# A change to a kernel

A Trainium2 kernel in raw Bass. Each change is traced through the code before it is run; then its result is given, and at the end why.

## The inputs

From the reference program:

~~~python
D_MODEL = 1024
BATCH = 1
SEQ = 256
DEPTH = 2
N_MIXERS = 4
F32 = jnp.float32
ROPE_THETA = 10000.0
DEEPNORM_ALPHA = (2.0 * DEPTH) ** 0.25
DEEPNORM_BETA = (8.0 * DEPTH) ** -0.25
LN_EPS = 1e-5
NEG_INF = -1e30
D_FF = ((8 * D_MODEL + 3 * 256 - 1) // (3 * 256)) * 256
RWKV_HEAD_DIM = 64
RWKV_HEADS = D_MODEL // RWKV_HEAD_DIM
RWKV_LORA_DECAY = 64
RWKV_LORA_ICLR = 64
RWKV_LORA_GATE = 128
RWKV_GN_EPS = 64e-5
GDN_HEAD_DIM = 128
GDN_HEADS = D_MODEL // GDN_HEAD_DIM
GDN_CONV = 4
GDN_CHUNK = 64
GDN_QKV = 3 * GDN_HEADS * GDN_HEAD_DIM
GDN_PROJ = 4 * GDN_HEADS * GDN_HEAD_DIM + 2 * GDN_HEADS
DIFF_HEADS = 8
DIFF_HEAD_DIM = D_MODEL // (2 * DIFF_HEADS)
ATTN_Q_BLOCK = 128
SWA_HEAD_DIM = 64
SWA_Q_HEADS = D_MODEL // SWA_HEAD_DIM
SWA_KV_HEADS = SWA_Q_HEADS // 8
SWA_WINDOW = 128
SWA_QKV = (SWA_Q_HEADS + 2 * SWA_KV_HEADS) * SWA_HEAD_DIM
N_META = 16
BLOCK = 128
SSD_HEADS = 8
SSD_HEAD_DIM = 64
SSD_D = SSD_HEADS * SSD_HEAD_DIM
SSD_GROUPS = 2
SSD_STATE = 64
def setup_inputs(seed=0):
    out = dict(first_inputs(seed))
    for name, value in second_inputs(seed + 1).items():
        if name != "x":
            out[name + "_2"] = value
    return out
def setup_inputs(seed=0):
    import zlib
    import numpy as np
    out = dict(_drawn_inputs(seed))
    spreads = {}
    factors = {'rwkv_w1': 8.0,
     'rwkv_w2': 8.0,
     'rwkv_a0': 5.752,
     'rwkv_k_k': 4.178,
     'rwkv_gn_g': 8.0,
     'rwkv_gn_b': 8.0,
     'gdn_norm_g': 8.0,
     'conv_b_2': 6.205,
     'd_skip_2': 8.0,
     'ssd_norm_g_2': 7.804,
     'fox_f_b_2': 27.984,
     'mla_q_norm_g_2': 8.0,
     'mla_kv_norm_g_2': 8.0}
    for name, (base, spread) in spreads.items():
        noise = np.random.default_rng([zlib.crc32(name.encode()), seed]).standard_normal(out[name].shape)
        drawn = base * np.exp(spread * noise) if base else spread * noise
        out[name] = jnp.asarray(drawn.astype(out[name].dtype))
    for name, factor in factors.items():
        out[name] = (out[name] * factor).astype(out[name].dtype)
    return out
~~~

## The kernel

This version passes the check below. Parts that the changes do not touch are left out, as marked.

~~~python
from contextlib import ExitStack
import numpy as np
import concourse.bass as bass
from concourse import mybir
ALU = mybir.AluOpType
ACT = mybir.ActivationFunctionType
F32 = mybir.dt.float32
F32R = mybir.dt.float32r
AX_X = mybir.AxisListType.X
P = 128
D = 1024
DT = D // P
SEQ = 256
META = 16
TALL = META + SEQ
DEPTH = 2
ALPHA = (2.0 * DEPTH) ** 0.25
FF = 2816
FT = FF // P
BLOCKS = 16
RING = 5
HIGHS = 3
SLOTS = 10
EPS_LN = 1e-5
NEG = -1e30
DECAY_SCALE = float(np.exp(-0.5))
BANKS = 8
PIECES = [(0, 1), (0, 0)] + [(0, q) for q in range(2, 6)] + [(1, q) for q in range(6)]
FIRST = 2
PIECE_SLABS = 4
ADA_SLABS = len(PIECES) * PIECE_SLABS
# ... lines 32 to 37 stand in the diff
        while len(m) % BLOCKS:
            m.append(("pad", 0, 0, 0))
    m += _dense("rwkv_k", 0, 8, 8)
    m += _dense("w1a1", 0, 1, 8)
    m += _dense("w2a2", 0, 8, 1)
    m += _dense("rwkv_r", 0, 8, 8)
    m += _dense("rwkv_v", 0, 8, 8)
    m += _dense("g1", 0, 1, 8)
# ... lines 46 to 71 stand in the diff
                m += _dense("ukv", i, 4, 1)
                m += _dense("mix_out", i, 8, 8)
# ... lines 74 to 77 left out
STAGES = ("ffn", "gdn", "ffn", "ffn", "mixer", "ffn", "ffn", "mixer", "ffn")
STAGE_SLABS = {"ffn": FT * 24 // BLOCKS, "gdn": -(-(1 + 32 * 8) // BLOCKS), "mixer": -(-(1 + 21 * 8) // BLOCKS)}
STAGE_AT = [sum(STAGE_SLABS[x] for x in STAGES[:n]) for n in range(len(STAGES) + 1)]
# ... lines 81 to 84 left out
def param_columns():
    cols, at = {}, 0
    def add(name, n):
        nonlocal at
        cols[name] = at
        at += n
# ... lines 91 to 116 left out
def constants():
    parts, cols, at = [], {}, 0
    def add(name, a):
        nonlocal at
        a = np.asarray(a, np.float32)
        full = np.zeros((P, a.shape[1]), np.float32)
        full[: a.shape[0]] = a
        cols[name] = at
        at += a.shape[1]
        parts.append(full)
# ... lines 127 to 139 left out
        add(f"level{l}", lv[l])
    add("hsel", np.concatenate([(np.arange(16)[None, :] == 2 * j + r // 64) for j in range(8)], 1))
# ... lines 142 to 147 stand in the diff
    add("half", np.stack([i < 64, i >= 64], 1))
# ... lines 149 to 159 left out
        self.sent, self.taken, self.last = {}, {}, None
    def sig(self, sem):
        self.sent[sem] = self.sent.get(sem, 0) + 1
        self.last = (sem, self.sent[sem])
        return sem
    def nth(self, sem, n=1):
        self.taken[sem] = self.taken.get(sem, 0) + n
        return self.taken[sem]
def first_and_second_block(nc, stream, ada, params, consts, xin, cin, meta, out):
# ... lines 169 to 173 left out
    nv, na, ng = nc.vector, nc.scalar, nc.gpsimd
    with ExitStack() as ctx:
        def sb(name, shape):
            return ctx.enter_context(nc.sbuf_tensor(name, shape, F32))
        def sem(name):
            return ctx.enter_context(nc.semaphore(name))
# ... lines 180 to 190 left out
        arena = over("arena", [P, SLOTS, DT, TALL], F32, arena_at)
# ... lines 192 to 198 left out
        one = sb("one", [P, 1])
        acc = sb("acc", [P, 2, D])
# ... lines 201 to 203 left out
        small = sb("small", [P, 3, TALL])
        silu_t = sb("silu_t", [P, 2, TALL])
# ... lines 206 to 210 left out
        cols = sb("cols", [P, 64])
# ... lines 212 to 214 left out
        bank = [ctx.enter_context(nc.psum_tensor(f"bank{b}", [P, 512], F32)) for b in range(BANKS)]
        slab_loaded = [sem(f"slab_loaded{s}") for s in range(RING)]
        slab_used = sem("slab_used")
        inputs_loaded, cond_loaded, consts_loaded = sem("inputs_loaded"), sem("cond_loaded"), sem("consts_loaded")
        ada_loaded = [sem(f"ada_loaded{n}") for n in range(HIGHS)]
        ada_used, first_piece, later_piece = sem("ada_used"), sem("first_piece"), sem("later_piece")
        piece_summed, ada_scaled = sem("piece_summed"), sem("ada_scaled")
        stored = sem("stored")
# ... lines 223 to 229 stand in the diff
        full_for_vector, full_for_scalar = full["vector"], full["scalar"]
        free = {r: [sem(f"bank{b}_free_by_{r}") for b in range(BANKS)] for r in ("vector", "scalar")}
        cond_ready = sem("cond_ready")
        gate_full, silu_ready = sem("gate_full"), sem("silu_ready")
# ... lines 234 to 239 stand in the diff
        v2p, a2p = sem("vector_result_for_tensor"), sem("scalar_result_for_tensor")
# ... lines 241 to 246 stand in the diff
            return arena[:, i, j, t0:t0 + T]
        def pc(name, j=0, rows=P, width=1):
            return par[0:rows, PC[name] + j:PC[name] + j + width]
        def cm(name, w=P, off=0, rows=P, r0=0):
            return con[r0:rows, CC[name] + off:CC[name] + off + w]
        ident = cm("ident")
        def input_high(stage, k, T):
            return input_parts[stage][:, k, TALL - T:TALL]
        def input_rest(k, T):
            return input_parts["low"][:, k, TALL - T:TALL]
        def hidden_high(f, T):
            return hidden_parts["high"][:, f, 0:T]
# ... lines 259 to 276 left out
        def xview(T):
            return TALL - T
# ... lines 279 to 316 left out
        def _(eng):
# ... lines 318 to 320 left out
            def freed(b):
                r = prev[b] or "vector"
                n = pe.nth(free[r][b], 1 if prev[b] else 0)
                prev[b] = None
                return free[r][b], n
            def mm(o, l, r, start=True, stop_=True, hold=False):
                ins = nc.tensor.matmul(o, l, r, start=start, stop=stop_, skip_group_check=True)
                if owed and not hold:
                    ins.then_inc(owed.pop(0), 1)
                return ins
# ... lines 331 to 335 left out
            def closing(b, reader):
                prev[b] = reader
                return full[reader][b]
            def told(b, reader):
                return full[reader][b]
# ... lines 341 to 354 left out
            def split_block(key):
                while M[at[0]][0] == "pad":
                    at[0] += 1
                n = at[0]
                assert M[n] == key, (M[n], key)
                s = n // BLOCKS
                q = HL.index(s)
                if n % BLOCKS == 0:
                    by_vector = sum(low_by_vector_engine(x) for x in range(q + 1))
                    if low_by_vector_engine(q):
                        eng.wait_ge(low_by_vector, by_vector)
                    else:
                        eng.wait_ge(low_by_gpsimd, q + 1 - by_vector)
                    left(s)
                at[0] += 1
                return high[:, q % HIGHS, n % BLOCKS, :], ring_low[:, s % RING, n % BLOCKS, :]
            def by_parts(o, w_high, w_low, x_high, x_low, first, last, signal=None):
                mm(o, w_high, x_high, first, False)
                mm(o, w_low, x_high, False, False)
                m = mm(o, w_high, x_low, False, last, hold=last and signal is not None)
                if last and signal is not None:
                    m.then_inc(signal, 1)
# ... lines 377 to 382 stand in the diff
                    eng.wait_ge(*freed(b))
                    for k in range(DT):
                        split_product(bank[b][:, 0:T], (name, layer, n0 + n, k), input_high(stage, k, T),
                                      input_rest(k, T), k == 0, k == DT - 1, closing(b, reader))
                    prev[b] = freed_by or reader
            def project(name, layer, n_tiles, k_tiles, rhs, T, banks, reader, n0=0, ready=None, final=False, freed_by=None):
                for n in range(n_tiles):
                    b = banks[n % len(banks)]
                    eng.wait_ge(*freed(b))
                    for k in range(k_tiles):
# ... lines 393 to 396 left out
                        if k == k_tiles - 1:
                            m.then_inc(closing(b, reader), 1)
# ... lines 399 to 402 left out
            def residual(n):
# ... lines 404 to 459 stand in the diff
            def row_sums(src_slot, b, reader, sel, width, wait=None):
# ... lines 461 to 657 left out
            sum_piece(len(PIECES) - 1, 0, later_piece)
            out_projection("rwkv_out", 0, 8, lambda k: tl(5, k), SEQ)
# ... lines 660 to 670 stand in the diff
            for k in range(8):
# ... lines 672 to 678 stand in the diff
            row_sums(8, 4, "vector", "hsel8", 8)
# ... lines 680 to 779 left out
            def by_packed(o, lhs, rhs, hold):
                for i, (s0, sn) in enumerate(QT):
# ... lines 782 to 795 stand in the diff
                eng.wait_ge(*freed(4))
# ... lines 797 to 921 left out
            for l in range(DEPTH):
# ... lines 923 to 929 left out
                norm(T)
        @block.scalar
# ... lines 932 to 944 stand in the diff
                if q >= HIGHS:
                    eng.wait_ge(slab_used, HL[q - HIGHS] + 1)
                act(high[:, q % HIGHS], ring[:, s % RING], ACT.Copy).then_inc(a.sig(high_ready), 1)
            def scaled(a_slab):
                at = a_slab % HIGHS
                eng.wait_ge(ada_loaded[at], 16 * (a_slab // HIGHS + 1))
                for half in range(2):
                    k = 2 * (a_slab % PIECE_SLABS) + half
                    piece = a_slab // PIECE_SLABS
                    to = ada_ring[:, at, half] if k else acc[:, piece % 2]
                    if k == 0:
                        eng.wait_ge(piece_summed, piece - 1)
                    act(to, ada_ring[:, at, half], ACT.Copy, scale=cond[:, k:k + 1]).then_inc(a.sig(ada_scaled), 1)
# ... lines 958 to 965 stand in the diff
                        continue
                    act(tl(US, j, T, t0), tl(9, j, T), ACT.Identity, bias=lnc[:, n, 1, j:j + 1],
# ... lines 968 to 982 stand in the diff
                    eng.wait_ge(full_for_scalar[b], a.nth(full_for_scalar[b]))
                    act(dst(n), bank[b][:, 0:T], func, **{k: v(n) for k, v in kw.items()}).then_inc(a.sig(last if last and n == n_tiles - 1 else free["scalar"][b]), 1)
            eng.wait_ge(cond_loaded, 16)
            act(cond[:, :], cond[:, :], ACT.Silu).then_inc(a.sig(cond_ready), 1)
            eng.wait_ge(inputs_loaded, 48)
            B4 = [0, 1, 2, 3]
# ... lines 989 to 1041 left out
            act(slot(3)[:, :, 0:SEQ], slot(5)[:, :, 0:SEQ], ACT.Square).then_inc(a.sig(a2p), 1)
            eng.wait_ge(v2a, a.nth(v2a))
            act(small[0:16, 2, 0:SEQ], small[0:16, 2, 0:SEQ], ACT.Sqrt).then_inc(a.sig(a2v), 1)
            eng.wait_ge(ada_used, ADA_SLABS)
# ... lines 1046 to 1068 stand in the diff
                    weights_high(STAGE_AT[1] + HIGHS + n // 2)
            eng.wait_ge(*a.last)
            act(slot(8)[:, :, 0:SEQ], slot(2)[:, :, 0:SEQ], ACT.Square).then_inc(a.sig(astep), 1)
            act(slot(3)[:, :, 0:SEQ], slot(4)[:, :, 0:SEQ], ACT.Square).then_inc(a.sig(a2p), 1)
# ... lines 1073 to 1105 left out
            act(slot(8)[:, :, 0:SEQ], slot(7)[:, :, 0:SEQ], ACT.Square).then_inc(a.sig(a2p), 1)
            eng.wait_ge(v2a, a.nth(v2a))
            act(small[0:8, 2, 0:SEQ], small[0:8, 2, 0:SEQ], ACT.Sqrt).then_inc(a.sig(a2v), 1)
            first_highs(2)
# ... lines 1110 to 1127 stand in the diff
                        weights_high(STAGE_AT[4 + 3 * l] + HIGHS + n // 2)
                for n in range(13):
                    b = n % 4
                    eng.wait_ge(full_for_scalar[b], a.nth(full_for_scalar[b]))
# ... lines 1132 to 1160 left out
                for h in range(8):
                    for i, (s0, sn) in enumerate(QT):
# ... lines 1163 to 1165 left out
                        act(PKT[0:sn, h % 2, PK[i]:PK[i] + T - s0], bank[b][0:sn, o:o + T - s0], ACT.Exp,
                                 bias=cols[0:sn, 24 * i + 12 + h - 0:24 * i + 13 + h] if 0 else decay_col(i, h, sn)).then_inc(a.sig(a2v if i == 2 else astep), 1)
# ... lines 1168 to 1180 left out
                for h in range(8):
                    for i, (q0, qn) in enumerate(QT):
                        b, o = ((2 * (h % 2), 0), (2 * (h % 2), P), (2 * (h % 2) + 1, 0))[i]
                        eng.wait_ge(v2a, a.nth(v2a))
                        act(prob(h)[0:qn, i, 0:q0 + qn], bank[b][0:qn, o:o + q0 + qn], ACT.Exp,
                                 bias=cols[0:qn, 52 + i:53 + i], accum_out=cols[0:qn, 56 + i:57 + i]).then_inc(a.sig(a2v), 1)
                    if h:
                        turned(h - 1)
# ... lines 1189 to 1259 stand in the diff
                        eng.wait_ge(full_for_vector[p], v.nth(full_for_vector[p]))
                        nv.tensor_tensor(ZZ[:, 2 * p:2 * p + 2], bank[p][:, 0:256].rearrange("p (n f) -> p n f", n=2),
                                              over_tiles(cm(f"level{l}"), 2, P), ALU.mult).then_inc(v.sig(v2p), 1)
                    for p in range(2):
                        eng.wait_ge(full_for_vector[2 + p], v.nth(full_for_vector[2 + p]))
                        first = 0 if l < levels - 1 else 1
# ... lines 1266 to 1314 left out
            def lerp(i, s):
                for j in range(DT):
                    nv.scalar_tensor_tensor(out=tl(s, j), in0=tl(9, j), scalar=pc("mu", 8 * i + j),
                                                 in1=tl(US, j, SEQ, META), op0=ALU.mult, op1=ALU.add).then_inc(v.sig(lerp_ready), 1)
            lerp(1, 2)
# ... lines 1320 to 1326 stand in the diff
            lerp(0, 3)
# ... lines 1328 to 1496 left out
            def decay_rows():
                softplus(8, SEQ)
                R = lambda n: arena[0:8, 9, n, 0:SEQ]
                nv.tensor_scalar(R(6), R(7), cols[0:8, 48:49], -1.0, ALU.mult, ALU.mult).then_inc(v.sig(vstep), 1)
                eng.wait_ge(*v.last)
                for c in range(2):
                    cs = slice(P * c, P * c + P)
# ... lines 1504 to 1510 stand in the diff
            eng.wait_ge(full_for_vector[5], v.nth(full_for_vector[5]))
# ... lines 1512 to 1571 left out
                nv.tensor_tensor(cols[0:12, 50:51], pc(f"dtb{l}", rows=12), cm("sign12", 1, 0, 12), ALU.mult).then_inc(v.sig(v2a), 1)
# ... lines 1573 to 1611 left out
                    nv.tensor_scalar(tl(8, 4 + g, T), tl(2, 4, T), cm("half", 1, g), None, ALU.mult).then_inc(v.sig(vstep), 1)
# ... lines 1613 to 1687 left out
        def _(eng):
            g = Counts()
            g.sent[ada_used] = FIRST * PIECE_SLABS
            def rest(out, whole, part, signal):
                ng.tensor_tensor(out, whole, part, ALU.subtract).then_inc(signal, 1)
# ... lines 1693 to 1707 stand in the diff
                        rest(hidden_rest(f, T), tl(6 + f // DT, f % DT, T), hidden_high(f, T).bitcast(F32), hidden_low)
                for q in range(q0 + HIGHS, STAGE_AT[n + 1]):
# ... lines 1710 to 1712 left out
            for n in range(FIRST, len(PIECES)):
                for k in range(DT):
# ... lines 1715 to 1717 left out
                    if k:
                        if k > 1:
                            eng.wait_ge(*g.last)
# ... lines 1721 to 1726 stand in the diff
                    rest(input_parts["low"][:, :, 0:META], arena[:, US, :, 0:META],
                         input_parts["ffn"][:, :, 0:META].bitcast(F32), meta_low)
                stage(n, SEQ if n < 3 else TALL, SEQ if n < 4 else TALL)
def _pack_stream(x):
    def padded(a, rows=P, width=P):
        full = np.zeros((rows, width), np.float32)
# ... lines 1733 to 1767 left out
    for at, (name, layer, n, k) in enumerate(m):
# ... lines 1769 to 1779 left out
    cols = param_columns()
# ... lines 1781 to 1833 left out
~~~

## The check

Each version is built for the chip and then run in the instruction-level simulator with its race detector on. The run must end, and the outputs must be finite and agree with the reference within bounds. A version can fail by a data race, a semaphore race, a deadlock, NaN or inf, wrong values, a read of memory that it has not written, or a refusal by the build. The simulator fills memory that was never written with NaN and refuses most reads of bytes that still belong to an earlier tile. The race detector takes semaphore waits and drains, with what follows from them, as order. Queue order serves between TensorE's matmuls and transposes, except in the row-tile case below; on another engine it does not order a compute instruction's write after an earlier compute instruction's read, whatever the distance. It also counts as data races, when nothing orders them, two engines on one PSUM bank and 32-partition quadrant, reads included; two matmuls from different row tiles of one tiling mode into one bank and quadrant; and two Pool instructions in which different Q7 cores both read or both write the same 16 partitions, the cores being counted from each operand's start partition. A wait on an engine's compute instruction covers its earlier compute instructions. Most reads of SBUF or PSUM bytes last written under another tensor's name are refused, padding included.

## Change 1, to the kernel above

~~~diff
--- before.py
+++ after.py
@@ -32,6 +32,10 @@
 PROJ_SLABS = 14
 def _dense(name, layer, n_tiles, k_tiles):
     return [(name, layer, n, k) for n in range(n_tiles) for k in range(k_tiles)]
+def _first_four(tiles, k_tiles):
+    return [(*tile, k) for k in range(k_tiles) for tile in tiles]
+def ffn_first(gate, up, layer, up0):
+    return [(gate, layer, 0), (up, layer, up0), (gate, layer, 1), (up, layer, up0 + 1)]
 def manifest():
     m = []
     def whole_slab():
@@ -46,26 +50,31 @@
     m += _dense("g2", 0, 8, 1)
     m += _dense("rwkv_out", 0, 8, 8)
     whole_slab()
-    for n in range(FT):
+    m += _first_four(ffn_first("ffn_in", "ffn_in", 0, FT), 8)
+    for n in range(2, FT):
         m += [("ffn_in", 0, n, k) for k in range(8)] + [("ffn_in", 0, FT + n, k) for k in range(8)]
     m += _dense("ffn_out", 0, 8, FT)
+    m += _first_four([("gdn_in", 0, n) for n in range(4)], 8)
     m += [("gdn_ba", 0, 0, 0)]
-    m += _dense("gdn_in", 0, 32, 8)
+    m += _dense("gdn_in", 0, 32, 8)[32:]
     whole_slab()
     m += _dense("gdn_out", 0, 8, 8)
     whole_slab()
-    for n in range(FT):
+    m += _first_four(ffn_first("ffn_in", "ffn_in", 1, FT), 8)
+    for n in range(2, FT):
         m += [("ffn_in", 1, n, k) for k in range(8)] + [("ffn_in", 1, FT + n, k) for k in range(8)]
     m += _dense("ffn_out", 1, 8, FT)
     for i in range(DEPTH):
         for f in (1, 2):
             whole_slab()
-            for n in range(FT):
+            m += _first_four(ffn_first(f"gate{f}", f"up{f}", i, 0), 8)
+            for n in range(2, FT):
                 m += [(f"gate{f}", i, n, k) for k in range(8)] + [(f"up{f}", i, n, k) for k in range(8)]
             m += _dense(f"down{f}", i, 8, FT)
             if f == 1:
+                m += _first_four([("mix_in", i, n) for n in range(4)], 8)
                 m += [("dtf", i, 0, 0)]
-                m += _dense("mix_in", i, 19, 8)
+                m += _dense("mix_in", i, 19, 8)[32:]
                 m += _dense("kr", i, 2, 8)
                 whole_slab()
                 m += _dense("uq", i, 4, 2)
@@ -142,6 +151,7 @@
     add("hselT", np.concatenate([(np.arange(16)[:, None] == 2 * j + c // 64) for j in range(8)], 1))
     add("sel12", np.concatenate([np.repeat(np.arange(12)[:, None] == h, P, 1) for h in range(12)], 1))
     add("mean", np.full((P, P), 1.0 / D))
+    add("half_mean", np.full((P, P), 2.0 / D))
     add("sign12", np.where(np.arange(12) < 8, 1.0, -1.0)[:, None])
     add("hsel8", np.concatenate([np.repeat(np.arange(8)[None, :] == j, P, 0) for j in range(8)], 1))
     add("reset64", np.broadcast_to((np.arange(SEQ) % 64 != 0)[None, :], (P, SEQ)))
@@ -223,7 +233,7 @@
         high_ready = sem("weights_high_ready")
         low_by_gpsimd, low_by_vector = sem("weights_low_by_gpsimd"), sem("weights_low_by_vector")
         hidden_low = sem("hidden_low")
-        input_low, input_whole, meta_low, a2g = sem("input_low"), sem("input_whole"), sem("meta_low"), sem("meta_high")
+        input_low, meta_low, a2g = sem("input_low"), sem("meta_low"), sem("meta_high")
         output_ready = sem("output_ready")
         vstep, astep, pool_step = sem("vector_step"), sem("scalar_step"), sem("pool_step")
         full = {r: [sem(f"bank{b}_full_for_{r}") for b in range(BANKS)] for r in ("vector", "scalar")}
@@ -234,6 +244,8 @@
         up_full, hidden_ready = sem("up_full"), sem("hidden_ready")
         resid_ready = sem("resid_ready")
         centered, squared = sem("centered"), sem("squared")
+        square_added, base_ready, sums_ready = sem("square_added"), sem("residual_base_ready"), sem("base_sums_ready")
+        shift_ready, shift_squared = sem("shift_ready"), sem("shift_squared")
         var_ready, std_ready = sem("var_ready"), sem("std_ready")
         normed, input_high_ready = sem("normed"), sem("input_high_ready")
         lerp_ready, lerp_used = sem("lerp_ready"), sem("lerp_used")
@@ -241,6 +253,10 @@
         v2a, a2v = sem("vector_result_for_scalar"), sem("scalar_result_for_vector")
         p2v = sem("tensor_done_for_vector")
         XAS, US = 0, 1
+        def x_sums(half, T):
+            return acc[:, 0, TALL * half:TALL * half + T]
+        def square_sums(T):
+            return acc[:, 1, 0:T]
         def slot(i):
             return arena[:, i]
         def tl(i, j, T=SEQ, t0=0):
@@ -377,6 +393,21 @@
             def split_product(o, key, x_high, x_low, first, last, signal=None):
                 w_high, w_low = split_block(key)
                 by_parts(o, w_high, w_low, x_high, x_low, first, last, signal)
+            def first_four(stage, tiles, T, signals):
+                for b in range(4):
+                    eng.wait_ge(*freed(b))
+                for k in range(DT):
+                    eng.wait_ge(input_high_ready, pe.nth(input_high_ready))
+                    blocks = [split_block((*tile, k)) for tile in tiles]
+                    x_high, x_low = input_high(stage, k, T), input_rest(k, T)
+                    for b, (w_high, w_low) in enumerate(blocks):
+                        mm(bank[b][:, 0:T], w_high, x_high, k == 0, False)
+                        mm(bank[b][:, 0:T], w_low, x_high, False, False)
+                    eng.wait_ge(input_low, pe.nth(input_low))
+                    for b, (w_high, w_low) in enumerate(blocks):
+                        m = mm(bank[b][:, 0:T], w_high, x_low, False, k == DT - 1, hold=k == DT - 1)
+                        if k == DT - 1:
+                            m.then_inc(signals[b], 1)
             def project_by_parts(stage, name, layer, n_tiles, T, banks, reader, n0=0, freed_by=None):
                 for n in range(n_tiles):
                     b = banks[n % len(banks)]
@@ -404,56 +435,67 @@
                 while resid["got"] < n:
                     eng.wait_ge(resid_ready, pe.nth(resid_ready))
                     resid["got"] += 1
+            def shift(T):
+                for b in (1, 2, 3):
+                    eng.wait_ge(*freed(b))
+                mm(bank[3][:, 0:T], cm("half_mean"), x_sums(0, T), True, True, hold=True).then_inc(told(3, "vector"), 1)
+            def early_mean(T):
+                residual(7)
+                eng.wait_ge(*freed(4))
+                mm(bank[4][:, 0:T], cm("mean"), x_sums(0, T), True, False)
+                mm(bank[4][:, 0:T], cm("mean"), x_sums(1, T), False, False)
             def out_projection(name, layer, k_tiles, rhs, T, n0=0):
                 resid["got"] = 0
                 for n in range(DT):
                     b = 6 + n % 2
                     eng.wait_ge(*freed(b))
                     residual(n - 1)
+                    if n == 5:
+                        shift(T)
                     for k in range(k_tiles):
+                        if n == 7 and k == 5:
+                            early_mean(T)
                         m = mm(bank[b][:, 0:T], w((name, layer, n, k)), rhs(k), k == 0, k == k_tiles - 1,
                                hold=k == k_tiles - 1)
                         if k == k_tiles - 1:
                             m.then_inc(full["vector"][b], 1)
             def norm(T):
                 t0 = xview(T)
-                eng.wait_ge(*freed(4))
-                for j in range(DT):
-                    residual(j + 1)
-                    m = mm(bank[4][:, 0:T], cm("mean"), tl(XAS, j, T, t0), j == 0, j == DT - 1, hold=j == DT - 1)
-                    if j == DT - 1:
-                        m.then_inc(told(4, "vector"), 1)
                 eng.wait_ge(*freed(5))
-                for j in range(DT):
-                    if j % 2 == 0:
-                        eng.wait_ge(squared, pe.nth(squared))
-                    m = mm(bank[5][:, 0:T], cm("mean"), tl(9, j, T), j == 0, j == DT - 1, hold=j == DT - 1)
-                    if j == DT - 1:
-                        m.then_inc(told(5, "vector"), 1)
+                eng.wait_ge(square_added, pe.nth(square_added, 6))
+                mm(bank[5][:, 0:T], cm("mean"), square_sums(T), True, False)
+                residual(8)
+                mm(bank[4][:, 0:T], cm("mean"), tl(XAS, 7, T, t0), False, True, hold=True).then_inc(told(4, "vector"), 1)
+                eng.wait_ge(squared, pe.nth(squared, 8))
+                mm(bank[5][:, 0:T], cm("mean"), tl(9, 7, T), False, True, hold=True).then_inc(told(5, "vector"), 1)
             def ffn(name_g, name_u, name_d, layer, T, up0):
-                for b in range(4):
-                    eng.wait_ge(*freed(b))
-                for f in range(FT):
-                    if f >= 2:
+                first_four("ffn", ffn_first(name_g, name_u, layer, up0), T, (gate_full, up_full, gate_full, up_full))
+                for f in range(2, FT):
+                    if f >= 3:
                         eng.wait_ge(hidden_ready, pe.nth(hidden_ready))
-                    g, u = 2 * (f % 2), 2 * (f % 2) + 1
+                    else:
+                        eng.wait_ge(*freed(4))
+                        eng.wait_ge(*freed(5))
+                    g, u = 2 * (f % 3), 2 * (f % 3) + 1
                     for k in range(DT):
-                        if f == 0:
-                            eng.wait_ge(input_low, pe.nth(input_low))
                         split_product(bank[g][:, 0:T], (name_g, layer, f, k), input_high("ffn", k, T), input_rest(k, T),
                                       k == 0, k == 7, gate_full)
                     for k in range(DT):
                         split_product(bank[u][:, 0:T], (name_u, layer, up0 + f, k), input_high("ffn", k, T),
                                       input_rest(k, T), k == 0, k == 7, up_full)
-                pe.nth(hidden_ready, 2)
+                pe.nth(hidden_ready, 3)
                 resid["got"] = 0
                 for n in range(DT):
                     b = 6 + n % 2
                     eng.wait_ge(*freed(b))
                     residual(n - 1)
+                    if n == 5:
+                        shift(T)
                     for k in range(FT):
                         if n == 0:
                             eng.wait_ge(hidden_low, pe.nth(hidden_low))
+                        if n == 7 and k == 10:
+                            early_mean(T)
                         split_product(bank[b][:, 0:T], (name_d, layer, n, k), hidden_high(k, T),
                                       hidden_rest(k, T), k == 0, k == FT - 1, full["vector"][b])
                 left(at[0] // BLOCKS)
@@ -660,11 +702,12 @@
             norm(SEQ)
             ffn("ffn_in", "ffn_in", "ffn_out", 0, SEQ, FT)
             norm(SEQ)
+            first_four("gdn", [("gdn_in", 0, n) for n in range(4)], SEQ, [closing(b, "vector") for b in B4])
+            prev[0:4] = ["scalar"] * 4
             eng.wait_ge(*freed(4))
             eng.wait_ge(*freed(5))
             w_high, w_low = split_block(("gdn_ba", 0, 0, 0))
             for k in range(8):
-                eng.wait_ge(input_low, pe.nth(input_low))
                 c = slice(16 * k, 16 * k + 8)
                 by_parts(bank[4][0:8, 0:SEQ], w_high[:, c], w_low[:, c], input_high("gdn", k, SEQ),
                          input_rest(k, SEQ), k == 0, k == 7, told(4, "scalar"))
@@ -672,7 +715,7 @@
                 c = slice(16 * k + 8, 16 * k + 16)
                 by_parts(bank[5][0:8, 0:SEQ], w_high[:, c], w_low[:, c], input_high("gdn", k, SEQ),
                          input_rest(k, SEQ), k == 0, k == 7, told(5, "scalar"))
-            project_by_parts("gdn", "gdn_in", 0, 24, SEQ, B4, "vector", freed_by="scalar")
+            project_by_parts("gdn", "gdn_in", 0, 20, SEQ, B4, "vector", n0=4, freed_by="scalar")
             project_by_parts("gdn", "gdn_in", 0, 8, SEQ, B4, "scalar", n0=24)
             left(-(-at[0] // BLOCKS))
             eng.wait_ge(a2p, pe.nth(a2p))
@@ -782,14 +825,15 @@
                     m = mm(o[:, s0:T], lhs(i, sn), rhs[0:sn, PK[i]:PK[i] + T - s0], i == 0, i == 2, hold=hold and i == 2)
                 return m
             def mixer(l):
+                first_four("mixer", [("mix_in", l, n) for n in range(4)], T, [closing(b, "vector") for b in B4])
+                prev[0:4] = ["scalar"] * 4
                 eng.wait_ge(*freed(4))
                 w_high, w_low = split_block(("dtf", l, 0, 0))
                 for k in range(8):
-                    eng.wait_ge(input_low, pe.nth(input_low))
                     c = slice(12 * k, 12 * k + 12)
                     by_parts(bank[4][0:12, 0:T], w_high[:, c], w_low[:, c], input_high("mixer", k, T),
                              input_rest(k, T), k == 0, k == 7, told(4, "scalar"))
-                project_by_parts("mixer", "mix_in", l, 6, T, B4, "vector", freed_by="scalar")
+                project_by_parts("mixer", "mix_in", l, 2, T, B4, "vector", n0=4, freed_by="scalar")
                 project_by_parts("mixer", "mix_in", l, 13, T, B4, "scalar", n0=6)
                 project_by_parts("mixer", "kr", l, 1, T, [6], "vector")
                 eng.wait_ge(a2p, pe.nth(a2p))
@@ -932,13 +976,23 @@
         def _(eng):
             a = Counts()
             act = na.activation
-            def norm(T, last=False):
-                t0 = xview(T)
-                for q in range(4):
+            def norm(T, highs=()):
+                act(cols[0:1, 61:62], one[0:1, :], ACT.Sqrt).then_inc(a.sig(astep), 1)
+                for j in range(7):
                     eng.wait_ge(centered, a.nth(centered))
-                    act(arena[:, 9, 2 * q:2 * q + 2, 0:T], arena[:, XAS, 2 * q:2 * q + 2, t0:t0 + T], ACT.Square).then_inc(a.sig(squared), 1)
+                    if j >= 3:
+                        eng.wait_ge(square_added, a.nth(square_added))
+                    to = bank[1 + j % 2][:, 0:T] if j else square_sums(T)
+                    act(to, tl(9, j, T), ACT.Square).then_inc(a.sig(squared), 1)
+                    if j >= 5 and highs:
+                        weights_high(highs[j - 5])
+                a.nth(square_added, 2)
+                eng.wait_ge(centered, a.nth(centered))
+                act(tl(9, 7, T), tl(9, 7, T), ACT.Square).then_inc(a.sig(squared), 1)
+                eng.wait_ge(shift_ready, a.nth(shift_ready))
+                act(small[:, 0, 0:T], small[:, 0, 0:T], ACT.Square).then_inc(a.sig(shift_squared), 1)
                 eng.wait_ge(var_ready, a.nth(var_ready))
-                act(small[:, 1, 0:T], small[:, 0, 0:T], ACT.Sqrt).then_inc(a.sig(std_ready), 1)
+                act(small[:, 1, 0:T], small[:, 1, 0:T], ACT.Sqrt).then_inc(a.sig(std_ready), 1)
             def weights_high(q):
                 s = HL[q]
                 eng.wait_ge(slab_loaded[s % RING], 16 * (s // RING + 1))
@@ -958,8 +1012,7 @@
             def norm_out(n, T, signal=input_high_ready):
                 t0 = xview(T)
                 for j in range(DT):
-                    if j % 2 == 0:
-                        eng.wait_ge(normed, a.nth(normed))
+                    eng.wait_ge(normed, a.nth(normed))
                     if n < len(STAGES):
                         act(input_high(STAGES[n], j, T), tl(9, j, T), ACT.Identity, bias=lnc[:, n, 1, j:j + 1],
                             scale=lnc[:, n, 0, j:j + 1]).then_inc(a.sig(signal), 1)
@@ -968,15 +1021,22 @@
                              scale=lnc[:, n, 0, j:j + 1]).then_inc(a.sig(signal), 1)
             def ffn(n, T):
                 q0 = STAGE_AT[n]
+                weights_high(q0 + 2)
+                weights_high(q0 + 3)
                 for f in range(FT):
                     eng.wait_ge(gate_full, a.nth(gate_full))
-                    act(silu_t[:, f % 2, 0:T], bank[2 * (f % 2)][:, 0:T], ACT.Silu).then_inc(a.sig(silu_ready), 1)
-                    weights_high(q0 + HIGHS + f)
-                for q in range(q0 + HIGHS + FT, STAGE_AT[n + 1]):
+                    if f >= 2:
+                        eng.wait_ge(hidden_ready, a.nth(hidden_ready))
+                    act(silu_t[:, f % 2, 0:T], bank[2 * (f % 3)][:, 0:T], ACT.Silu).then_inc(a.sig(silu_ready), 1)
+                    weights_high(q0 + 4 + f)
+                a.nth(hidden_ready, 2)
+                for q in range(q0 + 4 + FT, STAGE_AT[n + 1]):
                     weights_high(q)
             def first_highs(n):
-                for q in range(HIGHS):
+                for q in range(2):
                     weights_high(STAGE_AT[n] + q)
+            def next_highs(n):
+                return (STAGE_AT[n], STAGE_AT[n] + 1)
             def copies(n_tiles, banks, dst, func=ACT.Copy, T=SEQ, last=None, **kw):
                 for n in range(n_tiles):
                     b = banks[n % len(banks)]
@@ -1046,23 +1106,24 @@
             first_highs(0)
             norm(SEQ), norm_out(0, SEQ)
             ffn(0, SEQ)
-            first_highs(1)
-            norm(SEQ), norm_out(1, SEQ)
+            norm(SEQ, next_highs(1)), norm_out(1, SEQ)
+            weights_high(STAGE_AT[1] + 2)
             rows8 = lambda n, T=SEQ, r=8: arena[0:r, 9, n, 0:T]
-            eng.wait_ge(full_for_scalar[4], a.nth(full_for_scalar[4]))
             eng.wait_ge(v2a, a.nth(v2a))
-            act(rows8(0), bank[4][0:8, 0:SEQ], ACT.Sigmoid).then_inc(a.sig(astep), 1)
-            eng.wait_ge(full_for_scalar[5], a.nth(full_for_scalar[5]))
-            act(rows8(1), bank[5][0:8, 0:SEQ], ACT.Identity, bias=pc("gdn_dtb", rows=8)).then_inc(a.sig(astep), 1)
-            eng.wait_ge(*a.last)
             def soft(r, T, alog):
                 act(rows8(2, T, r), rows8(1, T, r), ACT.Abs).then_inc(a.sig(astep), 1)
                 eng.wait_ge(*a.last)
                 act(cols[0:r, 48:49], pc(alog, rows=r), ACT.Exp).then_inc(a.sig(astep), 1)
                 act(rows8(2, T, r), rows8(2, T, r), ACT.Exp, scale=-1.0).then_inc(a.sig(a2v), 1)
-            soft(8, SEQ, "gdn_alog")
             for n in range(24):
                 b = n % 4
+                if n == 3:
+                    eng.wait_ge(full_for_scalar[4], a.nth(full_for_scalar[4]))
+                    act(rows8(0), bank[4][0:8, 0:SEQ], ACT.Sigmoid).then_inc(a.sig(astep), 1)
+                    eng.wait_ge(full_for_scalar[5], a.nth(full_for_scalar[5]))
+                    act(rows8(1), bank[5][0:8, 0:SEQ], ACT.Identity, bias=pc("gdn_dtb", rows=8)).then_inc(a.sig(astep), 1)
+                    eng.wait_ge(*a.last)
+                    soft(8, SEQ, "gdn_alog")
                 eng.wait_ge(v2a, a.nth(v2a))
                 act(tl((2, 4, 5)[n // 8], n % 8), XX[:, b].rearrange("p a f -> p (a f)"), ACT.Silu).then_inc(a.sig(free["scalar"][b]), 1)
                 if n % 2 == 0:
@@ -1110,18 +1171,19 @@
             norm(SEQ), norm_out(2, SEQ)
             ffn(2, SEQ)
             act(input_parts["ffn"][:, :, 0:META], arena[:, US, :, 0:META], ACT.Copy).then_inc(a.sig(a2g), 1)
-            first_highs(3)
-            norm(SEQ), norm_out(3, SEQ)
+            norm(SEQ, next_highs(3)), norm_out(3, SEQ)
             T = TALL
             QT = ((0, 128), (128, 128), (256, 16))
             def mixer(l):
-                eng.wait_ge(full_for_scalar[4], a.nth(full_for_scalar[4]))
+                weights_high(STAGE_AT[4 + 3 * l] + 2)
                 eng.wait_ge(v2a, a.nth(v2a))
-                act(rows8(1, T, 12), bank[4][0:12, 0:T], ACT.Identity, bias=cols[0:12, 50:51], scale=cm("sign12", 1, 0, 12)).then_inc(a.sig(astep), 1)
-                eng.wait_ge(*a.last)
-                soft(12, T, f"alog{l}")
                 for n in range(6):
                     b = n % 4
+                    if n == 3:
+                        eng.wait_ge(full_for_scalar[4], a.nth(full_for_scalar[4]))
+                        act(rows8(1, T, 12), bank[4][0:12, 0:T], ACT.Identity, bias=cols[0:12, 50:51], scale=cm("sign12", 1, 0, 12)).then_inc(a.sig(astep), 1)
+                        eng.wait_ge(*a.last)
+                        soft(12, T, f"alog{l}")
                     eng.wait_ge(v2a, a.nth(v2a))
                     act(tl(2, n, T), tl(3, 4 + b, T), ACT.Silu, bias=pc(f"conv_b{l}", n)).then_inc(a.sig(free["scalar"][b]), 1)
                     if n % 2 == 0:
@@ -1189,71 +1251,126 @@
                 turned(7)
             for l in range(DEPTH):
                 ffn(3 + 3 * l, T)
-                first_highs(4 + 3 * l)
-                norm(T), norm_out(4 + 3 * l, T)
+                norm(T, next_highs(4 + 3 * l)), norm_out(4 + 3 * l, T)
                 mixer(l)
                 first_highs(5 + 3 * l)
                 norm(T), norm_out(5 + 3 * l, T)
                 ffn(5 + 3 * l, T)
-                if l < DEPTH - 1:
-                    first_highs(6 + 3 * l)
-                norm(T)
+                norm(T, next_highs(6 + 3 * l) if l < DEPTH - 1 else ())
                 norm_out(6 + 3 * l, T, output_ready if l == DEPTH - 1 else input_high_ready)
         @block.vector
         def _(eng):
             v = Counts()
+            def over_tiles(ap, n, T):
+                return ap.unsqueeze(1).to_broadcast([P, n, T])
             def residual(T, coef=None, scale=1.0):
                 t0 = xview(T)
+                added = {}
+                squares = square_sums(T)
+                def less_shift(j):
+                    nv.tensor_tensor(tl(9, j, T), tl(XAS, j, T, t0), bank[3][:, 0:T], ALU.subtract).then_inc(v.sig(centered), 1)
+                def add_square(j):
+                    eng.wait_ge(squared, v.nth(squared, 2 if j == 1 else 1))
+                    if j > 1:
+                        eng.wait_ge(*added["squares"])
+                    nv.tensor_tensor(squares, squares, bank[1 + j % 2][:, 0:T], ALU.add).then_inc(v.sig(square_added), 1)
+                    added["squares"] = v.last
                 for j in range(DT):
                     b = 6 + j % 2
+                    by = coef(j) if coef else scale
+                    if j == 0:
+                        eng.wait_ge(sums_ready, v.nth(sums_ready))
                     eng.wait_ge(full_for_vector[b], v.nth(full_for_vector[b]))
+                    if j < 7:
+                        if j % 4:
+                            eng.wait_ge(*added["x"])
+                        s_ = x_sums(j // 4, T)
+                        nv.scalar_tensor_tensor(out=s_, in0=bank[b][:, 0:T], scalar=by, in1=s_,
+                                                op0=ALU.mult, op1=ALU.add).then_inc(v.sig(vstep), 1)
+                        added["x"] = v.last
                     nv.scalar_tensor_tensor(out=tl(XAS, j, T, t0), in0=bank[b][:, 0:T],
-                                                 scalar=coef(j) if coef else scale, in1=tl(XAS, j, T, t0),
+                                                 scalar=by, in1=tl(XAS, j, T, t0),
                                                  op0=ALU.mult, op1=ALU.add).then_inc(v.sig(resid_ready), 1)
-            def over_tiles(ap, n, T):
-                return ap.unsqueeze(1).to_broadcast([P, n, T])
+                    if j == 4:
+                        eng.wait_ge(full_for_vector[3], v.nth(full_for_vector[3]))
+                        for i in range(4):
+                            less_shift(i)
+                        nv.tensor_copy(small[:, 1, 0:T], bank[3][:, 0:T]).then_inc(v.sig(vstep), 1)
+                        add_square(1)
+                        add_square(2)
+                    if j >= 4:
+                        eng.wait_ge(resid_ready, v.sent[resid_ready])
+                        less_shift(j)
+                    if j in (4, 5, 6):
+                        add_square(j - 1)
+                    if j == 6:
+                        add_square(6)
+                v.nth(squared)
             def norm(n, T, done=None):
                 t0 = xview(T)
-                eng.wait_ge(*v.last)
                 eng.wait_ge(full_for_vector[4], v.nth(full_for_vector[4]))
-                for q in range(4):
+                nv.tensor_tensor(small[:, 0, 0:T], bank[4][:, 0:T], small[:, 1, 0:T], ALU.subtract).then_inc(v.sig(shift_ready), 1)
+                def center(q):
                     x = arena[:, XAS, 2 * q:2 * q + 2, t0:t0 + T]
-                    nv.tensor_tensor(x, x, over_tiles(bank[4][:, 0:T], 2, T), ALU.subtract).then_inc(v.sig(centered), 1)
+                    nv.tensor_tensor(x, x, over_tiles(bank[4][:, 0:T], 2, T), ALU.subtract).then_inc(v.sig(vstep), 1)
+                    return v.last
+                centers = [center(0)]
                 eng.wait_ge(full_for_vector[5], v.nth(full_for_vector[5]))
-                nv.tensor_scalar(small[:, 0, 0:T], bank[5][:, 0:T], 1.0, EPS_LN, ALU.mult, ALU.add).then_inc(v.sig(var_ready), 1)
+                eng.wait_ge(shift_squared, v.nth(shift_squared))
+                nv.scalar_tensor_tensor(out=small[:, 1, 0:T], in0=bank[5][:, 0:T], scalar=EPS_LN, in1=small[:, 0, 0:T],
+                                        op0=ALU.add, op1=ALU.subtract).then_inc(v.sig(var_ready), 1)
+                centers.append(center(1))
                 eng.wait_ge(std_ready, v.nth(std_ready))
                 nv.reciprocal(small[:, 2, 0:T], small[:, 1, 0:T]).then_inc(v.sig(vstep), 1)
                 eng.wait_ge(*v.last)
-                def normed_pair(q):
-                    nv.tensor_tensor(arena[:, 9, 2 * q:2 * q + 2, 0:T], arena[:, XAS, 2 * q:2 * q + 2, t0:t0 + T],
-                                     over_tiles(small[:, 2, 0:T], 2, T), ALU.mult).then_inc(v.sig(normed), 1)
+                def normed_tile(j):
+                    eng.wait_ge(*centers[j // 2])
+                    nv.tensor_tensor(tl(9, j, T), tl(XAS, j, T, t0), small[:, 2, 0:T], ALU.mult).then_inc(v.sig(normed), 1)
                     return v.last
                 if n == len(STAGES):
-                    for q in range(4):
-                        normed_pair(q)
+                    centers += [center(2), center(3)]
+                    for j in range(DT):
+                        normed_tile(j)
                     return
-                after = normed_pair(0)
+                after = [normed_tile(0), normed_tile(1)]
+                lows = 0
                 for q in range(4):
-                    before, after = after, normed_pair(q + 1) if q < 3 else None
-                    eng.wait_ge(*before)
+                    before = after
+                    wholes = []
                     for j in (2 * q, 2 * q + 1):
+                        eng.wait_ge(*before[j % 2])
                         nv.tensor_scalar(tl(US, j, T, t0), tl(9, j, T), lnc[:, n, 0, j:j + 1], lnc[:, n, 1, j:j + 1],
-                                         ALU.mult, ALU.add).then_inc(v.sig(input_whole), 1)
+                                         ALU.mult, ALU.add).then_inc(v.sig(vstep), 1)
+                        wholes.append(v.last)
+                    if q == 0:
+                        centers += [center(2), center(3)]
+                    for j in (2 * q, 2 * q + 1):
+                        eng.wait_ge(input_high_ready, v.nth(input_high_ready))
+                        eng.wait_ge(*wholes[j % 2])
+                        nv.tensor_tensor(input_rest(j, T), tl(US, j, T, t0), input_high(STAGES[n], j, T).bitcast(F32),
+                                         ALU.subtract).then_inc(v.sig(input_low), 1)
+                    if q < 3:
+                        after = [normed_tile(2 * q + 2), normed_tile(2 * q + 3)]
                 for j in range(DT):
                     nv.tensor_scalar(tl(XAS, j, T, t0), tl(9, j, T), lnc[:, n, 2, j:j + 1], lnc[:, n, 3, j:j + 1],
-                                          ALU.mult, ALU.add).then_inc(v.sig((done or vstep) if j == DT - 1 else vstep), 1)
+                                          ALU.mult, ALU.add).then_inc(v.sig(base_ready if j == DT - 1 else vstep), 1)
+                if done is not None:
+                    nv.memset(cols[:, 62:63], 0.0).then_inc(v.sig(done), 1)
             def weights_low(q):
                 eng.wait_ge(high_ready, q + 1)
                 nv.tensor_tensor(ring_low[:, HL[q] % RING], ring[:, HL[q] % RING], high[:, q % HIGHS].bitcast(F32),
                                  ALU.subtract).then_inc(low_by_vector, 1)
             def ffn(n, T):
                 q0 = STAGE_AT[n]
+                weights_low(q0 + HIGHS)
                 for f in range(FT):
                     eng.wait_ge(silu_ready, v.nth(silu_ready))
                     eng.wait_ge(up_full, v.nth(up_full))
-                    nv.tensor_tensor(tl(6 + f // DT, f % DT, T), silu_t[:, f % 2, 0:T], bank[2 * (f % 2) + 1][:, 0:T], ALU.mult).then_inc(v.sig(vstep), 1)
-                    nv.tensor_tensor(hidden_high(f, T), silu_t[:, f % 2, 0:T], bank[2 * (f % 2) + 1][:, 0:T], ALU.mult).then_inc(v.sig(hidden_ready), 1)
-                    weights_low(q0 + HIGHS + f)
+                    up = bank[2 * (f % 3) + 1][:, 0:T]
+                    nv.tensor_tensor(tl(6 + f // DT, f % DT, T), silu_t[:, f % 2, 0:T], up, ALU.mult).then_inc(v.sig(vstep), 1)
+                    nv.tensor_tensor(hidden_high(f, T), silu_t[:, f % 2, 0:T], up, ALU.mult).then_inc(v.sig(hidden_ready), 1)
+                    if f < FT - 1:
+                        weights_low(q0 + HIGHS + 1 + f)
             def inverse(levels):
                 for l in range(1, levels):
                     for p in range(2):
@@ -1320,7 +1437,7 @@
             lerp(3, 3)
             x = arena[:, XAS, :, META:TALL]
             nv.tensor_scalar(x, x, ALPHA, None, ALU.mult).then_inc(v.sig(vstep), 1)
-            nv.tensor_scalar(arena[:, XAS, :, 0:META], arena[:, US, :, 0:META], ALPHA, None, ALU.mult).then_inc(v.sig(vstep), 1)
+            nv.tensor_scalar(arena[:, XAS, :, 0:META], arena[:, US, :, 0:META], ALPHA, None, ALU.mult).then_inc(v.sig(base_ready), 1)
             eng.wait_ge(lerp_used, v.nth(lerp_used))
             lerp(4, 2)
             eng.wait_ge(lerp_used, v.nth(lerp_used))
@@ -1504,7 +1621,7 @@
                     nv.tensor_tensor_scan(R(4)[:, cs], cm("ones", P, 0, 8), R(6)[:, cs], 0.0, ALU.mult, ALU.add).then_inc(v.sig(vstep), 1)
             for n in range(24):
                 convolve(n, n % 4, XX[:, n % 4].rearrange("p a f -> p (a f)"), SEQ, "gdn_conv", 24)
-                if n == 3:
+                if n == 5:
                     decay_rows()
             eng.wait_ge(full_for_vector[4], v.nth(full_for_vector[4]))
             nv.tensor_scalar(small[0:8, 2, 0:SEQ], bank[4][0:8, 0:SEQ], 1.0, 1e-6, ALU.mult, ALU.add).then_inc(v.sig(vstep), 1)
@@ -1693,15 +1810,23 @@
             def weights_low(q):
                 eng.wait_ge(high_ready, q + 1)
                 rest(ring_low[:, HL[q] % RING], ring[:, HL[q] % RING], high[:, q % HIGHS].bitcast(F32), low_by_gpsimd)
+            def base_sums(T):
+                t0 = xview(T)
+                eng.wait_ge(base_ready, g.nth(base_ready))
+                for half, js in ((0, (1, 2, 3)), (1, (5, 6))):
+                    s_ = x_sums(half, T)
+                    for j in js:
+                        if j > 4 * half + 1:
+                            eng.wait_ge(*g.last)
+                        first = tl(XAS, 4 * half, T, t0) if j == 4 * half + 1 else s_
+                        ng.tensor_tensor(s_, first, tl(XAS, j, T, t0), ALU.add).then_inc(g.sig(sums_ready if j == 6 else pool_step), 1)
             def stage(n, T, Tn):
                 q0 = STAGE_AT[n]
                 weights_low(q0)
                 weights_low(q0 + 1)
-                for j in range(DT):
-                    eng.wait_ge(input_high_ready, g.nth(input_high_ready))
-                    eng.wait_ge(input_whole, g.nth(input_whole))
-                    rest(input_rest(j, Tn), tl(US, j, Tn, xview(Tn)), input_high(STAGES[n], j, Tn).bitcast(F32), input_low)
+                eng.wait_ge(input_low, g.nth(input_low, DT))
                 weights_low(q0 + 2)
+                base_sums(T)
                 if STAGES[n] == "ffn":
                     for f in range(FT):
                         eng.wait_ge(hidden_ready, g.nth(hidden_ready))
@@ -1721,6 +1846,8 @@
                         ng.tensor_tensor(acc[:, n % 2], acc[:, n % 2], w_k, ALU.add).then_inc(g.sig(ada_used if k % 2 else pool_step), 1)
                 eng.wait_ge(*g.last)
                 ng.tensor_copy(acc[:, n % 2, 0:1], acc[:, n % 2, 0:1]).then_inc(later_piece, 1)
+            eng.wait_ge(piece_summed, len(PIECES) - 1)
+            base_sums(SEQ)
             for n in range(len(STAGES)):
                 if n == 3:
                     eng.wait_ge(a2g, 1)
~~~

### Trace

1. Hunks in diff order.
- Manifest: the first four tiles of each ffn, gdn and mixer stage are interleaved by k. `gdn_ba` and `dtf` move behind them.
- Constants: `half_mean` (128 columns).
- Semaphores: `input_whole` goes; `square_added`, `base_ready`, `sums_ready`, `shift_ready` and `shift_squared` arrive.
- `x_sums` uses `acc[:,0]`, `square_sums` uses `acc[:,1]`.
- TensorE: `first_four` (banks 0-3), `shift` (bank 3), `early_mean` (bank 4), `norm` (banks 4, 5), ffn over three bank pairs.
- ScalarE: squares into banks 1 and 2, weight highs inside `norm`, the ba/dtf work moved to n==3.
- VectorE: running sums in `residual`, a new `norm`, the low input parts, `weights_low` one earlier, `decay_rows` at n==5.
- Pool: `base_sums`; it no longer makes the low input parts.

2. Manifest. `_first_four` emits 4*8 = 32 blocks, two slabs. An ffn stage keeps 528 blocks = 33 slabs. gdn has 32+1+224 = 257, mixer 32+1+120+16 = 169, both as before. `[32:]` drops tiles 0-3. `project_by_parts` takes 20 tiles from n0=4, then 8 from 24; mixer takes 2 from 4, then 13 from 6. All keys match. In `ffn_first`, `up0` is FT or 0, matching `up0 + f`.

3. Slab release in `first_four`. Slabs change at k=0 and k=4, at the first block of the list, before any matmul of that k. `left(s)` is therefore owed to a matmul behind all reads of the old slab. At k=7 every closing matmul has `hold`, so its one increment is its signal.

4. ffn trips. f=0 is in banks 0,1; f=1 in 2,3; f=2 in 4,5; f=3 returns to 0,1 after hidden_ready 1. f=21 waits for 19, and `pe.nth(hidden_ready, 3)` gives 22. ScalarE waits for 20 and adds 2, also 22, so `silu_t[f % 2]` is rewritten only after VectorE has read f-2. Banks 4,5 at f=2: VectorE's centres 0-3 and variance read precede its first `input_low`, and TensorE has waited for all eight.

5. Do the weight queues of an ffn lock? ScalarE's high q0+3 needs slab q0 left, which is k=4 of `first_four`; that needs low q0+1 from Pool and inputs already issued. VectorE's low q0+3 follows. High q0+4 (after f=0) needs slab q0+1 left, at f=2. High q0+5 needs q0+2 left, at f=3, which needs hidden 1 and low q0+3, both ahead. VectorE covers q0+3 to q0+24 as before. ScalarE reaches q0+25 in the loop and goes on from q0+26. No cycle.

6. Highs inside `norm`. The down projection has 176 blocks. After square j=5, `highs[0]` needs the slab with blocks 128-143 left, at n=6, k=12; that needs only VectorE's resid 5. After square j=6, `highs[1]` needs block 160, n=7, k=6, before `early_mean` at k=10, with resid 6. `squared` is raised before each high. The final slab's owed increment rides on the bank 5 matmul, which waits for `square_added` 6; that needs square 6, already issued. High q0+2 comes after `norm_out`. This closes.

7. Square counts. ScalarE j=0 writes `acc[:,1]`, j=1 bank 2, j=2 bank 1. j=3 (bank 2) waits for add 1, j=4 (bank 1) for add 2, j=5 for 3, j=6 for 4; `a.nth(square_added, 2)` makes 6. VectorE takes 2+5 `squared` and one more, 8. TensorE takes 6 and 8. No bank is read and written at once. ScalarE's writes follow `centered`, which follows TensorE's bank 3 signal behind `freed` of banks 1-3. After an ffn, whose banks carry no `prev`, TensorE has waited for all 22 `hidden_low`, which follow every hidden product. fp32 writes by ScalarE into PSUM are legal, and each VectorE instruction has one PSUM tensor input.

8. Sums. Pool makes x0+x1+x2+x3 and x4+x5+x6, each step after a sum's first behind `g.last`. VectorE waits for `sums_ready` before its first addition or change of XAS. `shift` at n=5 follows `residual(4)`: tiles 0-3 are in the first sum, since each sum update precedes its `resid_ready`. `early_mean` follows `residual(7)`. Tile 7 closes bank 4. `base_ready`: one from the rwkv part and one from each of nine norms; `base_sums` runs 1+9 times.

9. Is `acc` free? `base_sums(SEQ)` waits for `piece_summed` 11. `scaled` waits for piece-1 before reusing the buffer of piece-2, so 11 means pieces 0-10 are done. Piece 11 is in `acc[:,1]`; the sums go to `acc[:,0]`. `square_sums` is first written after TensorE's `shift`, behind `sum_piece(len(PIECES) - 1, ...)`.

10. Arithmetic. 2/D over four tiles averages 512 values, giving s. Bank 5 is E[(x-s)^2], `small[:,0]` is mean-s and is squared; (bank5 + eps) - that is variance + eps. The estimate need not be exact.

11. VectorE order on itself. `less_shift(0..3)` reads XAS after full 3, which follows resid 4. From j=4 on there is a wait for its own `resid_ready`. `norm` reads `small[:,1]` after full 4, which follows `residual(8)`, later than the copy. Centre 0 rewrites tiles 0,1 after the same chain. Centres 2,3 come after full 5, which follows `squared` 8 and so `centered` 8. Overwriting `small[:,1]` follows its read through `shift_squared`. XAS is rewritten after the waits on `before`. Next time, slot 9 is rewritten after `sums_ready`, which follows `base_ready`.

12. Input parts. VectorE's low part waits for `input_high_ready` and its own whole tile. ScalarE needs only normed j+1, already issued. Each norm ahead of a stage gives 8 to TensorE, VectorE and Pool.

13. The low part of the META columns at stage 3 is still Pool's, but `input_low` is now VectorE's. Can TensorE read it too early? Pool issues the `meta_low` instruction and then `weights_low(q0)`, and `split_block` waits on `low_by_gpsimd` before the first matmul. That wait covers Pool's earlier instruction. The high META columns precede ScalarE's `input_high_ready`.

14. gdn. ScalarE n=0..2 needs convolutions 0..2 of banks from `first_four`. High q0+4 at n=2 needs slab q0+1 left, at `gdn_ba`, which needs low q0+2, whose high precedes the loop. n=3 waits for banks 4,5, then `soft`; VectorE asks at n=5. Slot 9 is rewritten by ScalarE after the `v2a` of the memset behind the base tiles. The mixer takes the same form; where its VectorE softplus stands is left out.

15. Early writes of slot 9. `less_shift(0)` writes `tl(9,0)` while TensorE still projects n=5..7. The rwkv operand is slot 5 and ffn reads `hidden_parts`; the gdn and mixer operands, the layout of `hidden_parts` and any other uses of `cols` 61 and 62 are left out. Nothing printed places a live operand there. `prev[0:4] = ...` needs a list, whose creation is also left out.

16. Weighing. No printed line gives a race, a cycle or a wrong sum. The riskiest new access is ScalarE's square into banks 1 and 2 beside VectorE's reads; `eng.wait_ge(square_added, a.nth(square_added))` closes it. The remainder is the early use of slot 9 and `acc` against unseen lines. The forecast is a pass.

Verdict before the run: it passes the check (chance of passing: 77 in 100).

### Result

The version deadlocked.

~~~text
DeadlockException: Deadlock detected!
simulate(): machine quiescent with 30 timeline(s) still parked — deadlock:
  core 0 I-17328: parked on SemWait { wait: SyncWait { sync_type: semaphore, id: 182, ant_name: Some("vector_result_for_scalar"), wait_mode: sem_ge_imm, wait_value: Some(11), wait_reg: None }, receive_overhead_ns: 8 }
  core 0 I-20514: parked on SemWait { wait: SyncWait { sync_type: semaphore, id: 129, ant_name: Some("bank0_full_for_vector"), wait_mode: sem_ge_imm, wait_value: Some(55), wait_reg: None }, receive_overhead_ns: 7 }
[cut]
~~~

## Trying a fix

One timeline is parked on vector_result_for_scalar at 11, another on bank0_full_for_vector at 55; the rest is cut. Likely these are ScalarE's and VectorE's waits for the first gdn tile, both starved by TensorE. The call `first_four("gdn", ..., [closing(b, "vector") for b in B4])` evaluates its list before its body. `closing` sets prev[b] to "vector", so `freed(b)` inside takes one more count of bank0_free_by_vector. Bank 0 was left by the ffn without a prev, so that count never comes and no matmul signals bank 0. Banks 1 to 3, cleared by `shift`, have the same phantom reader. The mixer call repeats the slip. A repair must name the signals without recording a reader before the wait; `told` returns the same semaphores, and `prev[0:4]` already records ScalarE afterwards.

~~~diff
--- before.py
+++ after.py
@@ -703,5 +703,5 @@
             ffn("ffn_in", "ffn_in", "ffn_out", 0, SEQ, FT)
             norm(SEQ)
-            first_four("gdn", [("gdn_in", 0, n) for n in range(4)], SEQ, [closing(b, "vector") for b in B4])
+            first_four("gdn", [("gdn_in", 0, n) for n in range(4)], SEQ, [told(b, "vector") for b in B4])
             prev[0:4] = ["scalar"] * 4
             eng.wait_ge(*freed(4))
@@ -826,5 +826,5 @@
                 return m
             def mixer(l):
-                first_four("mixer", [("mix_in", l, n) for n in range(4)], T, [closing(b, "vector") for b in B4])
+                first_four("mixer", [("mix_in", l, n) for n in range(4)], T, [told(b, "vector") for b in B4])
                 prev[0:4] = ["scalar"] * 4
                 eng.wait_ge(*freed(4))
~~~

With `told`, `freed` finds no reader recorded, so the four banks open at once after an ffn, and tile 4 of each bank still waits for ScalarE's release through `prev[0:4]`. Signal counts are unchanged. The risk is what the first fault hid: the mixer's VectorE softplus stands in left-out lines and needs `soft`, now at n==3, and the early writes of slot 9 meet unseen gdn and mixer operands. A pass is more likely than not. Chance of passing: 77 in 100.

The patched version passed the check.

The run confirms that with `told` in both calls the stages start and nothing further fails; the patched version was not run on a chip. The patch cures the fault and gives up neither overlap nor any part of the change. The two lines were run together, so the mixer's was not tested alone. The try's "tile 4 of each bank" should read the next tile in each bank: tiles 4 to 7 in gdn, and tiles 4, 5, 8 and 9 in the mixer. The link from the two parked waits to the first gdn tile, and the forecast's worries over softplus and slot 9, were guesses at left-out lines.

## Why change 1 failed

The deciding rule comes from Python and the printed helpers: an argument list is evaluated before the callee's first line, and a helper's side effect on `prev` happens with it. With `prev[b]` empty, `freed(b)` takes 0 and its wait is already met. Before the change, `project_by_parts` called `eng.wait_ge(*freed(b))` ahead of `closing(b, reader)`. A chip would hang too (not run), since the Trainium skill's page on debugging hangs lists unsatisfiable semaphore waits as a cause.

The trace in hindsight. Step 14 is where it went wrong: "ScalarE n=0..2 needs convolutions 0..2 of banks from `first_four`". It took for granted that `first_four` starts, and "The mixer takes the same form" carried the same fault along. Step 3 checked the slab release and the `hold` of the closing matmuls, not the call that builds their signals. Step 7 had noted that an ffn's banks "carry no `prev`", and step 15 touched `prev[0:4] = ...` only to ask whether `prev` is a list.

The printed `freed`, `closing` and `told` show the fault, and one trip for bank 0 is enough. The ffn call passes plain semaphores and is not affected.

Step 16's "No printed line gives a race, a cycle or a wrong sum" is therefore false. The block and slab counts in steps 2, 5 and 6 hold on a recount, and the patched version left them as they were.

To carry over. When a change passes the result of a bookkeeping helper as an argument, run the helper's side effect at the call, before the callee's first line, and recount each wait that the callee derives from that state.
